# A change to a kernel

A Trainium2 kernel in raw Bass. Each change is traced through the code before it is run; then its result is given, and at the end why.

## The inputs

From the reference program:

~~~python
D_MODEL = 1024
BATCH = 1
SEQ = 512
DEPTH = 1
DEC_BATCH = 1
DEC_SEQ = 64
PAST_LEN = 512
CHUNK = 64
Q_BLOCK = 128
EPS = 1e-6
R_HEADS = 4
R_DK = 128
R_DV = 2 * R_DK
ROPE_BASE = 10000.0
D_HEADS = 4
D_DH = 128
D_DV = 2 * D_DH
R_QK_W = R_HEADS * R_DK
R_V_W = R_HEADS * R_DV
D_QK_W = D_HEADS * 2 * D_DH
D_V_W = D_HEADS * D_DV
SPLITS = (R_QK_W, R_QK_W, R_V_W, R_V_W, D_QK_W, D_QK_W, D_V_W, D_MODEL, D_MODEL)
SPLIT_POINTS = tuple(int(s) for s in np.cumsum(SPLITS)[:-1])
IN_W = int(sum(SPLITS))
N_GROUPS = 4
EXP_PER_GROUP = 4
N_EXPERTS = N_GROUPS * EXP_PER_GROUP
TOP_K = 2
D_FF = 512
kernel_name = "hybrid_retention_diffattn_hmoe_stream_step"
F32 = jnp.float32
_drawn_inputs = setup_inputs
def setup_inputs(seed: int = 0) -> dict:
    key = jax.random.key(seed)
    ks = jax.random.split(key, 32)
    nrm = lambda k, shape, scale: jax.random.normal(k, shape, F32) * scale
    gain = lambda k, shape: 1.0 + 0.02 * jax.random.normal(k, shape, F32)
    L = DEPTH
    return {
        "x_prompt": nrm(ks[0], (BATCH, SEQ, D_MODEL), 1.0),
        "x_sample": nrm(ks[1], (DEC_BATCH, DEC_SEQ, D_MODEL), 1.0),
        "cache_k": nrm(ks[2], (L, DEC_BATCH, PAST_LEN, D_HEADS, 2 * D_DH), 1.0),
        "cache_v": nrm(ks[3], (L, DEC_BATCH, PAST_LEN, D_HEADS, D_DV), 1.0),
        "state_ret": nrm(ks[4], (L, DEC_BATCH, R_HEADS, R_DK, R_DV), 1.0),
        "g_mix": gain(ks[5], (L, D_MODEL)),
        "w_in": nrm(ks[6], (L, D_MODEL, IN_W), D_MODEL ** -0.5),
        "g_q": gain(ks[7], (L, D_DH)),
        "g_k": gain(ks[8], (L, D_DH)),
        "lambda_q1": nrm(ks[9], (L, D_DH), 0.1),
        "lambda_k1": nrm(ks[10], (L, D_DH), 0.1),
        "lambda_q2": nrm(ks[11], (L, D_DH), 0.1),
        "lambda_k2": nrm(ks[12], (L, D_DH), 0.1),
        "g_ret": gain(ks[13], (L, R_DV)),
        "w_ret_o": nrm(ks[14], (L, R_V_W, D_MODEL), R_V_W ** -0.5),
        "g_sub": gain(ks[15], (L, D_DV)),
        "w_diff_o": nrm(ks[16], (L, D_V_W, D_MODEL), D_V_W ** -0.5),
        "w_out": nrm(ks[17], (L, D_MODEL, D_MODEL), D_MODEL ** -0.5),
        "g_ffn": gain(ks[18], (L, D_MODEL)),
        "w_group": nrm(ks[19], (L, D_MODEL, N_GROUPS), D_MODEL ** -0.5),
        "b_group": nrm(ks[20], (L, N_GROUPS), 0.01),
        "w_expert": nrm(ks[21], (L, D_MODEL, N_EXPERTS), D_MODEL ** -0.5),
        "b_expert": nrm(ks[22], (L, N_EXPERTS), 0.01),
        "w_gate": nrm(ks[23], (L, N_EXPERTS, D_MODEL, D_FF), D_MODEL ** -0.5),
        "w_up": nrm(ks[24], (L, N_EXPERTS, D_MODEL, D_FF), D_MODEL ** -0.5),
        "w_down": nrm(ks[25], (L, N_EXPERTS, D_FF, D_MODEL), D_FF ** -0.5),
    }
def setup_inputs(seed=0):
    import zlib
    import numpy as np
    out = dict(_drawn_inputs(seed))
    spreads = {}
    factors = {'g_k': 2.703,
     'g_ret': 2.899,
     'g_sub': 7.526,
     'b_group': 18.273,
     'b_expert': 16.227,
     'g_ffn': 3.097}
    for name, (base, spread) in spreads.items():
        noise = np.random.default_rng([zlib.crc32(name.encode()), seed]).standard_normal(out[name].shape)
        drawn = base * np.exp(spread * noise) if base else spread * noise
        out[name] = __import__('jax').numpy.asarray(drawn.astype(out[name].dtype))
    for name, factor in factors.items():
        out[name] = (out[name] * factor).astype(out[name].dtype)
    return out
~~~

## The kernel

This version passes the check below. Parts that the changes do not touch are left out, as marked.

~~~python
import math
import numpy as np
import concourse.bass as bass
from concourse import mybir
P = 128
D_MODEL = 1024
PROMPT = 512
SAMPLE = 64
PAST = 512
CHUNK = 64
TT = 5
PT = PROMPT // P
ROWS = TT * P
REAL = PROMPT + SAMPLE
EPS = 1e-6
H = 4
DK = 128
DV = 256
IN_W = 8192
KC = D_MODEL // P
COLS = 512
# ... lines 22 to 30 left out
BLK = 2048
# ... lines 32 to 36 left out
PURE = 8
BPC = D_MODEL * COLS // P // BLK
N0 = CHUNKS * BPC
EB = 6
PASS_BLOCKS = EB * NE
UNITS = H * TT
# ... lines 43 to 49 stand in the diff
BY_PRODUCT = 3
FIRST_PARTS = ((0, 1), (1, 2), (2, 4), (4, 6), (6, 8))
SECTION = [("k", 4096, 0), ("k", 4608, 512), ("q", 3072, 0), ("q", 3584, 512), ("rq", 0, 0), ("rk", 512, 0),
           ("v", 5120, 0), ("v", 5632, 512), ("rv", 1024, 0), ("rv", 1536, 512), ("gd", 7168, 0), ("gd", 7680, 512),
           ("rg", 2048, 0), ("rg", 2560, 512), ("gr", 6144, 0), ("gr", 6656, 512)]
DVE_CHUNKS = [c for c, (kind, _, _) in enumerate(SECTION) if kind in ("k", "q", "rq", "rk")]
GAMMA = [1.0 - 2.0 ** (-5.0 - h) for h in range(H)]
def shape_constants():
# ... lines 58 to 81 left out
    ret = np.concatenate([dec.reshape(P, -1), inter.reshape(P, -1), wk.reshape(P, -1)], axis=1).astype(f)
# ... lines 83 to 86 left out
        self.eng, self.sem, self.n, self.base = eng, sem, 0, 0
# ... lines 88 to 91 left out
def build(nc, a, o):
# ... lines 93 to 95 left out
    end = [0]
    def at(name, shape, dt, offset):
        size = (2 if dt == mybir.dt.bfloat16 else 4) * int(np.prod(shape[1:]))
        end[0] = offset + (size + 31) // 32 * 32
        assert end[0] <= nc.sbuf_top, (name, end[0])
        return nc.alloc_sbuf_tensor_at(name, shape, dt, offset=offset)
    def after(name, shape, dt):
        return at(name, shape, dt, end[0])
# ... lines 104 to 121 left out
    end[0] = GSUB + 4 * (DV + 2 * DK)
# ... lines 123 to 133 left out
    X = end[0]
    stage_at = [X + 10240, X + 20480, X]
    stage = [at(f"stage{i}", [P, TT, COLS], f32, stage_at[i]) for i in range(3)]
# ... lines 137 to 139 left out
    warm = at("warm", [P, COLS], bf16, X + 51200)
    gmix_col = at("gmix_col", [P, KC], f32, X + 59392)
    sq_x = at("sq_x", [P, D_MODEL], f32, X + 98304)
    rot = at("rot", [P, 4, TT, DK // 2], f32, X + 77312)
# ... lines 144 to 152 stand in the diff
    vc_tok, vc_hi = after("vc_tok", [P, PT, DV], f32), after("vc_hi", [P, PT, DV], f32r)
    vc_lo = at("vc_lo", [P, PT, DV], f32r, X + 69120)
    end[0] = X + 77312
    kT1, qT1 = after("kT1", [P, 2, KEYS], f32), after("qT1", [P, 2, ROWS], f32)
    kT, qT = (kT0, kT1), (qT0, qT1)
# ... lines 158 to 165 left out
    kw = after("kw", [P, TT, DK], f32)
    q_int = after("q_int", [P, TT, P], f32)
# ... lines 168 to 180 stand in the diff
    gate_at = [X + 45056, X + 58880, X, X + 30720, X + 98304]
    gate = [at(f"gate{i}", [P, TT, COLS], f32, gate_at[i]) for i in range(5)]
    res0 = [at("res00", [P, COLS], f32, X + 53248), at("res01", [P, COLS], f32, X + 67072)]
# ... lines 184 to 234 left out
    assert end[0] <= X + 58880
    ps = nc.alloc_psum_tensor("ps", [P, 8, COLS], f32)
# ... lines 237 to 243 stand in the diff
    x_slots = scratch("x_slots", PAD + 2 * P, XW)
    y_dram = o["y"]
    def tiles(ap, c0, c1, t0=0, t1=TT):
        return ap[t0 * P:t1 * P, c0:c1].rearrange("(t p) c -> p t c", p=P)
    def sem(name):
        return nc.alloc_semaphore(name)
    raw_full = [sem(f"raw_full{s}") for s in range(RAW)]
    hi_ready, lo_ready, blocks_used = sem("hi_ready"), sem("lo_ready"), sem("blocks_used")
    gmix_in, ident_in, gen_in, x_scaled = sem("gmix_in"), sem("ident_in"), sem("gen_in"), sem("x_scaled")
# ... lines 253 to 257 left out
    x_padded, x_squared, ms_ready, rms_ready = sem("x_padded"), sem("x_squared"), sem("ms_ready"), sem("rms_ready")
    shi_ready, slo_ready = sem("shi_ready"), sem("slo_ready")
    act_step, dve_step, pool_step = sem("act_step"), sem("dve_step"), sem("pool_step")
    fold_ready, folded = sem("fold_ready"), sem("folded")
# ... lines 262 to 268 stand in the diff
    lam_dots, lam_exps = sem("lam_dots"), sem("lam_exps")
    scores_ready, max_ready, exp_ready = sem("scores_ready"), sem("max_ready"), sem("exp_ready")
    mix_ready = sem("mix_ready")
    av_ready, o_squared, o_copied = sem("av_ready"), sem("o_squared"), sem("o_copied")
    rqk_in = [sem("rqk_in0"), sem("rqk_in1")]
    rv_in = [sem("rv_in0"), sem("rv_in1")]
    st_loaded = sem("st_loaded")
    s_ready, s_decayed, kw_ready, qint_ready = sem("s_ready"), sem("s_decayed"), sem("kw_ready"), sem("qint_ready")
# ... lines 277 to 295 left out
    def chunk_block(n):
        c, half = divmod(n, BPC)
        if c < IN_CHUNKS:
            w, c0 = a["w_in"][0], SECTION[c][1]
        else:
            p, j = divmod(c - IN_CHUNKS, 2)
            w, c0 = a[("w_diff_o", "w_ret_o", "w_out")[p]][0], j * COLS
# ... lines 303 to 327 left out
    def dense_hi(act, n):
        act.wait_ge(raw_full[dense_raw(n)], 16 * (n // WR + 1 if n < LAST else 1))
        if n >= LAST:
            act.wait_ge(p_evacuated, TT * (3 + n - LAST))
        elif n >= WR:
            act.wait_ge(blocks_used, n - WR + 1)
        nc.scalar.copy(hi_slots[dense_hi_at(n)], raw_slots[dense_raw(n)]).then_inc(hi_ready, 1)
# ... lines 335 to 364 left out
    def wait_product(eng, ready, chunks_before, c, t):
        if t < TT - 1:
            eng.wait_ge(ready, (TT - 1) * (c - chunks_before) + t + 1)
        else:
            eng.wait_ge(blocks_used, BPC * (c + 1))
    def out_unit(x, t):
        return TT * x + t if x < 4 else 4 * TT + 2 * ORDER.index(t) + x - 4
    def wait_out(eng, x, t):
        if x < 4:
            wait_product(eng, p_ready, IN_CHUNKS, IN_CHUNKS + x, t)
        elif t != ORDER[-1]:
            eng.wait_ge(p_ready, 4 * (TT - 1) + 2 * ORDER.index(t) + x - 3)
        else:
            eng.wait_ge(blocks_used, BPC * (IN_CHUNKS + x + 1))
    def x2_done(t):
        return out_unit(5, t) + 1
    def product(out, s_h, s_l, w_h, w_l, first, last):
# ... lines 382 to 398 stand in the diff
    def values_split(h, t):
        return (TT + PT) * h + sum(len(V_TILES[k]) for k in range(t + 1))
    def value_parts(h, t, cached):
        if cached:
# ... lines 403 to 409 stand in the diff
        return (t + 1) * P if t < PT else PAST + SAMPLE
# ... lines 411 to 434 left out
    def _(sp):
        def dense_load(n):
            if n == LAST:
                sp.wait_ge(state_stored, 32 * H)
            elif n > LAST:
                sp.wait_ge(src_ready, 2 * TT)
            elif n >= WR:
                sp.wait_ge(blocks_used, n - WR + 1)
            sp.dma_start(raw_slots[dense_raw(n)].rearrange("p (k c) -> p k c", k=4), chunk_block(n))\
                .then_inc(raw_full[dense_raw(n)], 16)
        def load_x(t):
            sp.dma_start(x_tok[:, t, :], a["x_prompt"][0, t * P:(t + 1) * P, :]).then_inc(x_in[t], 16)
        for i, (k0, k1) in enumerate(FIRST_PARTS):
            sp.dma_start(xT[:, k0:k1, :], a["x_T"][k0 * P:k1 * P, :].rearrange("(k p) c -> p k c", p=P))\
                .then_inc(xT_in[i], 16)
            if i == 0:
                sp.dma_start(gmix_col[:, :], a["g_mix_col"]).then_inc(gmix_in, 16)
# ... lines 452 to 457 left out
            load_x(t)
# ... lines 459 to 466 stand in the diff
                sp.dma_start(x_slots[e * CAP:(e + EPG) * CAP, :].rearrange("(e c) x -> c e x", e=EPG)[0:P, :, :],
                             a["c_empty"][g % 2].unsqueeze(1).to_broadcast([P, EPG, XW])).then_inc(slots_empty, 16)
            elif g == NG:
                both = a["c_empty"].rearrange("s p x -> (s p) x")
                sp.dma_start(x_slots[PAD:PAD + 2 * P, :], both).then_inc(slots_empty, 16)
                sp.dma_start(y_dram[SINK:SINK + 2 * P, :], both[:, 0:D_MODEL]).then_inc(y_init, 16)
        def expert_load(j, i, q, e, kind, part):
            m = expert_block(i, q)
            if j is None and m < RAW:
                if m < 2:
                    sp.wait_ge(p_evacuated, TT * (m + 1))
                elif m < WR:
                    sp.wait_ge(blocks_used, LAST - 2)
                elif m < SPL:
                    sp.wait_ge(blocks_used, LAST - 1 + m - WR)
                elif m == SPL:
                    sp.wait_ge(y_init, 16 * TT)
                    sp.wait_ge(sample_kept, 16)
                    sp.wait_ge(row_ready, TT)
                    sp.wait_ge(x_loaded[1], 16)
# ... lines 487 to 491 left out
            if kind == "w_down":
                src = w[e, part * 256:(part + 1) * 256, :].rearrange("(p k) c -> p k c", p=P)
                dst = raw_of(i, q).rearrange("p (k c) -> p k c", k=2)
            else:
                src = w[e, part * 512:(part + 1) * 512, :].rearrange("(p k) c -> p k c", p=P)
# ... lines 497 to 513 left out
        sp.wait_ge(npass_ready, 1)
# ... lines 515 to 518 left out
        sp.wait_ge(y_half_landed, 16)
        for k in range(2):
            sp.wait_ge(y_scattered[k], 16 * (NE // 2))
    @block.gpsimd
    def _(pool):
        own = Steps(pool, pool_step)
        dma = pool.dma_start
# ... lines 526 to 529 left out
        dma(gret[:, :], a["g_ret"][0].partition_broadcast(P)).then_inc(rot_in, 16)
# ... lines 531 to 551 stand in the diff
            dma(v_tok[0:SAMPLE, h % 2, PT, :], z["v"][PROMPT:REAL, lo:up]).then_inc(v_in[h % 2], 16)
# ... lines 553 to 559 stand in the diff
        def load_state(h):
# ... lines 561 to 565 left out
        def load_gate(kind, half, i):
            c0 = half * COLS
            dma(gate[i][:, :, :], tiles(z[kind], c0, c0 + COLS)).then_inc(gate_in[i], 16)
        def load_residual(t):
            if t == 0:
                for k in range(2):
                    dma(res0[k][:, :], a["x_prompt"][0, 0:P, k * COLS:(k + 1) * COLS]).then_inc(res_in[0], 16)
            elif t < PT:
                dma(rows_out[:, t, 0:D_MODEL], a["x_prompt"][0, t * P:(t + 1) * P, :]).then_inc(res_in[t], 16)
            else:
# ... lines 576 to 583 stand in the diff
            if c in DVE_CHUNKS:
# ... lines 585 to 618 stand in the diff
                            pool.wait_ge(stage_stored[s], stored(PURE - 1, s))
                    else:
                        pool.wait_ge(av_ready, TT * h)
                        load_cached_values(h)
# ... lines 623 to 630 stand in the diff
                    dma(decay[:, :, :], c_ret[:, 0:H * P].rearrange("p (h c) -> p h c", h=H)).then_inc(ret_in, 16)
# ... lines 632 to 640 left out
            else:
                r = g - UNITS
                h = r // TT
                if r == 1:
# ... lines 645 to 653 stand in the diff
                    load_state(h)
                    if h + 1 < H:
                        load_ret_values(h + 1)
# ... lines 657 to 663 stand in the diff
            kind, _, c0 = SECTION[c]
            pool.wait_ge(z_evacuated, u + 1)
            dma(z[kind][t * P:(t + 1) * P, c0:c0 + COLS], ring[:, t, :]).then_inc(ring_stored[t], 16)
        pool.wait_ge(state_evacuated, UNITS)
        for k in range(TT):
            pool.wait_ge(ring_stored[k], 16 * (14 - PURE))
        load_gate("rg", 1, 3)
        for k in range(TT):
            pool.wait_ge(ring_stored[k], 16 * (IN_CHUNKS - PURE))
        load_gate("rg", 0, 2)
        load_gate("gd", 1, 1)
        pool.wait_ge(ro_squared, UNITS)
# ... lines 676 to 767 left out
    def _(act):
# ... lines 769 to 790 left out
        def source_hi(s, t, halves=(0, 1)):
            rows = P if t < PT else SAMPLE
            for half in halves:
# ... lines 794 to 797 left out
                c0 = source_column(s, t, half)
# ... lines 799 to 822 left out
        act.wait_ge(x_squared, TT)
        act.wait_ge(x_scaled, 1)
        def evacuate_z(c, t):
            u = TT * c + t
            kind = SECTION[c][0]
            func = {"rg": ACT.Silu, "gr": ACT.Sigmoid}.get(kind, ACT.Copy)
            wait_product(act, z_ready, 0, c, t)
            if c < PURE:
# ... lines 831 to 840 stand in the diff
                nc.scalar.activation(dst[:, t, :], ps[:, z_bank(u), :], func,
# ... lines 842 to 849 left out
        def evacuate(key, pairs):
            act.wait_ge(tr_ready, small_n[key] + 1)
            for n, (dst, src) in enumerate(pairs):
                ins = nc.scalar.copy(dst, src)
                if n == len(pairs) - 1:
                    ins.then_inc(tr_evacuated, 1)
# ... lines 856 to 871 stand in the diff
            evacuate(key, [(aT_hi[:, 0:n, :], small_bank(key)[:, 0:n * P].rearrange("p (k c) -> p k c", k=n))])
# ... lines 873 to 886 stand in the diff
            if u:
                act.wait_ge(o_squared, u)
            nc.scalar.activation(sq_att[:, :], od[:, t, h * DV:(h + 1) * DV], ACT.Square,
# ... lines 890 to 902 left out
        def root_x2(t):
            rows = slice(0, P if t < PT else SAMPLE)
            act.wait_ge(x2_squared, ORDER.index(t) + 1)
            nc.scalar.activation(x2_rms[rows, 0, t:t + 1], stat[rows, 0, t, 0:1], ACT.Sqrt, scale=1.0 / D_MODEL,
                                 bias=eps[rows, 0:1]).then_inc(x2_rooted, 1)
        def exps(t):
            rows = slice(0, P if t < PT else SAMPLE)
            act.wait_ge(top_ready, ORDER.index(t) + 1)
# ... lines 911 to 917 left out
        for c in range(PURE):
            kind = SECTION[c][0]
            for t in range(TT):
# ... lines 921 to 935 stand in the diff
        def values_hi(h, t):
# ... lines 937 to 939 left out
            for k, cached in V_TILES[t]:
# ... lines 941 to 944 left out
                src, hi, _ = value_parts(h, k, cached)
                nc.scalar.copy(hi, src).then_inc(vhi_ready, 1)
        for g in range(UNITS):
            h, t = divmod(g, TT)
# ... lines 949 to 956 stand in the diff
                nc.scalar.activation(prob[:, m, 0:width], scores_view(g)[:, m, :], ACT.Exp,
# ... lines 958 to 970 stand in the diff
            if g >= 2:
                square_o(g - 2)
        for r in range(UNITS):
            h, t = divmod(r, TT)
# ... lines 975 to 983 stand in the diff
                root()
            if r == UNITS - 1:
# ... lines 986 to 1110 left out
    def _(dve):
# ... lines 1112 to 1158 left out
        dve.wait_ge(x_squared, TT)
# ... lines 1160 to 1168 left out
        def normed_heads(c):
            heads = stage[c % 3][:, :, :].rearrange("p t (h c) -> p (t h) c", h=4)
            gain = gk if SECTION[c][0] == "k" else gq
            take_root()
            rstd = stat[:, 3, :, :].rearrange("p t (h o) -> p (t h) o", o=1).to_broadcast([P, TT * H, DK])
# ... lines 1174 to 1179 stand in the diff
            v.tensor_reduce(lam[:, 0:2], lam_in[:, 0::2, :], AX.X, ALU.add).then_inc(lam_dots, 1)
            dve.wait_ge(lam_exps, 1)
            own(v.tensor_tensor(lam[:, 0:1], lam[:, 2:3], lam[:, 3:4], ALU.subtract))
            own(v.tensor_scalar(lam[:, 1:2], lam[:, 0:1], LAM_INIT, None, ALU.add))
        for c, (kind, _, _) in enumerate(SECTION[0:PURE]):
            zc = stage[c % 3][:, :, :]
            if c in DVE_CHUNKS[1:]:
                dve.wait_ge(z_staged, DVE_CHUNKS.index(c))
            if c == PURE - 1:
                lambdas()
            for t in range(TT):
# ... lines 1191 to 1197 left out
                if kind in ("rq", "rk"):
# ... lines 1199 to 1213 left out
                    else:
                        last.then_inc(z_staged, 1)
                if c and t in (1, 2):
                    dense_lo(dve, 2 * c + 1 + t)
# ... lines 1218 to 1223 stand in the diff
            p1, p2 = prob[:, 0, 0:width], prob[:, 1, 0:width]
            own(v.reciprocal(coef[:, u, :], sums[:, u, :]))
# ... lines 1226 to 1228 left out
        def mixed_low(u):
            for k in range(mix_uses(u)):
                key = ("mix", u, k)
                dve.wait_ge(tr_evacuated, small_n[key] + 1)
                n, bank = min(u % TT + 1, PT), small_bank(key)
                if k == 0:
                    v.tensor_tensor(aT_lo[:, 0:n, :], bank[:, 0:n * P].rearrange("p (k c) -> p k c", k=n),
                                    aT_hi[:, 0:n, :].bitcast(f32), ALU.subtract).then_inc(mix_low, 1)
                else:
                    v.tensor_tensor(aT_lo[0:SAMPLE, PT, :], bank[0:SAMPLE, 0:P],
                                    aT_hi[0:SAMPLE, PT, :].bitcast(f32), ALU.subtract).then_inc(mix_low, 1)
        def values_lo(h, t):
            for n, (k, cached) in enumerate(V_TILES[t]):
                dve.wait_ge(vhi_ready, values_split(h, t) - len(V_TILES[t]) + n + 1)
                src, hi, lo = value_parts(h, k, cached)
                v.tensor_tensor(lo, src, hi.bitcast(f32), ALU.subtract).then_inc(vlo_ready, 1)
# ... lines 1245 to 1268 left out
        def head_norm(dst, t, gain):
            for h in range(H):
                part = dst[:, t, h * DV:(h + 1) * DV]
# ... lines 1272 to 1296 left out
        mixed_low(UNITS - 1)
        dve.wait_ge(ret_in, 48)
        for r in range(UNITS):
# ... lines 1300 to 1314 stand in the diff
                                ALU.mult).then_inc(kw_ready, 1)
            if t in (1, 2):
                dense_lo(dve, 2 * c + 1 + t)
            if r == 2:
                dve.wait_ge(o_squared, UNITS)
                ask_root(stat[:, 0, :, :], DV)
            if r == 3:
                take_root()
                own(v.tensor_scalar(stat[:, 3, :, :], stat[:, 3, :, :], 1.0 - LAM_INIT, None, ALU.mult))
                dve.wait_ge(o_copied, UNITS)
# ... lines 1325 to 1331 left out
            v.tensor_copy(ro[:, t, h * DV:(h + 1) * DV], ps[:, 7, 0:DV]).then_inc(ro_copied, 1)
# ... lines 1333 to 1339 left out
        def gated_ro(t):
            for ins in head_norm(ro, t, gret):
                own(ins)
            for k in range(2):
                dve.wait_ge(gate_in[2 + k], 16)
                part = ro[:, t, k * COLS:(k + 1) * COLS]
# ... lines 1346 to 1543 left out
        before = [own.n]
# ... lines 1545 to 1572 left out
        before[0] = own.n
# ... lines 1574 to 1578 left out
    def _(pe):
        mm, transpose = nc.tensor.matmul, nc.tensor.transpose
        def source(s, t, src, halves=(0, 1)):
# ... lines 1582 to 1588 stand in the diff
                    col = (4 * half + k) * P
                    last = transpose(ps[:, source_bank(u), k * P:(k + 1) * P], src[:, col:col + P], ident)
                last.then_inc(src_transposed, 1)
        def dense(s, c, t, ready, within=None):
# ... lines 1593 to 1604 left out
            bank, rows = ps[:, z_bank(u), :], slice(t * P, (t + 1) * P)
            for k in range(KC):
                half, kk = divmod(k, 4)
                n, cols = BPC * c + half, slice(kk * COLS, (kk + 1) * COLS)
# ... lines 1609 to 1621 left out
                last.then_inc(ready, 1)
# ... lines 1623 to 1631 stand in the diff
                last = transpose(out(bank), src, ident[0:rows, 0:rows])
# ... lines 1633 to 1664 stand in the diff
            for m in range(2):
                q = qT[hb][:, m, t * P:(t + 1) * P]
# ... lines 1667 to 1669 left out
                else:
                    first, width = base + m * (PAST + SAMPLE), PAST + SAMPLE
                    cut = COLS - first % COLS
                    mm(psf[:, first:first + cut], q, kT[hb][:, m, PROMPT:PROMPT + cut], start=True, stop=True)
                    last = mm(psf[:, first + cut:first + width], q, kT[hb][:, m, PROMPT + cut:KEYS],
                              start=True, stop=True)
# ... lines 1676 to 1681 stand in the diff
            if u % TT == PT:
                transposes(("mix", u, 1), [(lambda b: b[0:SAMPLE, 0:P], mixed[:, PAST:PAST + SAMPLE])])
        def weighted_values(u):
# ... lines 1685 to 1688 left out
            pe.wait_ge(mix_low, mixes.index(("mix", u, mix_uses(u) - 1)) + 1)
            out = ps[:, 7, 0:DV]
            if ut < PT:
                for k in range(ut + 1):
                    _, v_h, v_l = value_parts(uh, k, 0)
                    last = product(out, aT_hi[:, k, :], aT_lo[:, k, :], v_h, v_l, k == 0, k == ut)
            else:
                for k in range(PT):
                    _, v_h, v_l = value_parts(uh, k, 1)
                    product(out, aT_hi[:, k, :], aT_lo[:, k, :], v_h, v_l, k == 0, False)
                _, v_h, v_l = value_parts(uh, PT, 0)
                last = product(out, aT_hi[0:SAMPLE, PT, :], aT_lo[0:SAMPLE, PT, :], v_h, v_l, False, True)
            last.then_inc(av_ready, 1)
        def first_chunk():
            def rows(t):
                return slice(t * P, (t + 1) * P)
            for i, (k0, k1) in enumerate(FIRST_PARTS):
                pe.wait_ge(*first_count(i, hi_early, hi_ready))
                for k in range(k0, k1):
                    half, cols = k // 4, slice(k % 4 * COLS, (k % 4 + 1) * COLS)
# ... lines 1709 to 1725 left out
        for k in range(10):
# ... lines 1727 to 1738 stand in the diff
            h, t = divmod(g, TT)
# ... lines 1740 to 1762 stand in the diff
            hb = h % 2
            if t == 0:
                pe.wait_ge(rv_in[hb], 16 * (h // 2 + 1))
            pe.wait_ge(s_decayed, r + 1)
            if r == 0:
                pe.wait_ge(o_copied, UNITS)
# ... lines 1769 to 1772 left out
            if t:
                pe.wait_ge(qint_ready, h + 1)
# ... lines 1775 to 1780 left out
        def tile_state(r):
# ... lines 1782 to 1785 left out
            rows, cols = (P, slice(0, DV)) if t < PT else (SAMPLE, slice(DV, 2 * DV))
# ... lines 1787 to 1791 left out
        for r in range(UNITS):
            h, t = divmod(r, TT)
# ... lines 1794 to 1801 stand in the diff
            ret_out(r)
# ... lines 1803 to 1922 left out
        def down(j, i, e, q0, first=False, between=False):
# ... lines 1924 to 1926 left out
            for b in range(2):
                q = q0 + b
                pe.wait_ge(lo_ready, number(j, i, q) + 1)
                for kk in range(2):
                    for c in range(2):
                        k, cols = 2 * b + kk, slice((2 * kk + c) * COLS, (2 * kk + c + 1) * COLS)
# ... lines 1933 to 1937 left out
        def down_by_halves(j, e):
# ... lines 1939 to 1941 left out
            for c in range(2):
                for k in range(FK):
                    q, cols = k // 2, slice((2 * (k % 2) + c) * COLS, (2 * (k % 2) + c + 1) * COLS)
# ... lines 1945 to 1972 left out
        with pe.If(passes > 1):
            with pe.Fori(1, passes) as j:
# ... lines 1975 to 1981 stand in the diff
_OUTS = {"y": (SINK + 2 * P, D_MODEL), "k_new": (REAL, D_MODEL), "v_new": (REAL, D_MODEL),
         "s_prompt": (H, DK, DV), "s_sample": (H, DK, DV)}
# ... lines 1984 to 2002 left out
~~~

## The check

Each version is built for the chip and then run in the instruction-level simulator with its race detector on. The run must end, and the outputs must be finite and agree with the reference within bounds. A version can fail by a data race, a semaphore race, a deadlock, NaN or inf, wrong values, a read of memory that it has not written, or a refusal by the build. The simulator fills memory that was never written with NaN and refuses most reads of bytes that still belong to an earlier tile. The race detector takes semaphore waits and drains, with what follows from them, as order. Queue order serves between TensorE's matmuls and transposes, except in the row-tile case below; on another engine it does not order a compute instruction's write after an earlier compute instruction's read, whatever the distance. It also counts as data races, when nothing orders them, two engines on one PSUM bank and 32-partition quadrant, reads included; two matmuls from different row tiles of one tiling mode into one bank and quadrant; and two Pool instructions in which different Q7 cores both read or both write the same 16 partitions, the cores being counted from each operand's start partition. A wait on an engine's compute instruction covers its earlier compute instructions. Most reads of SBUF or PSUM bytes last written under another tensor's name are refused, padding included.

## Change 1, to the kernel above

~~~diff
--- before.py
+++ after.py
@@ -43,7 +43,9 @@
 KEYS = PROMPT + PAST + SAMPLE
 SC = DK ** -0.5
 NEG = -1e30
-HEAD_USES = 5
+BLOCK = 32
+STRIPS = P // BLOCK
+TURNED = 16 * STRIPS * TT
 LAM_INIT = 0.8 - 0.6 * math.exp(0.0)
 SINK = ROWS
 FILL_AT = 6
@@ -144,9 +146,8 @@
     rot_tmp = after("rot_tmp", [P, 4, H, DK // 2], f32)
     sq_tmp = after("sq_tmp", [P, COLS], f32)
     od = at("od", [P, TT, D_MODEL], f32, X + 10240)
-    k_tok = at("k_tok", [P, TT, DV], f32, X + 30720)
-    q_tok = at("q_tok", [P, TT, DV], f32, X + 39936)
-    kT0, qT0 = after("kT0", [P, 2, KEYS], f32), after("qT0", [P, 2, ROWS], f32)
+    turned = [at("turned0", [P, TT, COLS], f32, X + 30720), at("turned1", [P, TT, COLS], f32, X + 58880)]
+    kT0, qT0 = at("kT0", [P, 2, KEYS], f32, X + 45056), after("qT0", [P, 2, ROWS], f32)
     assert end[0] == X + 58880
     v_tok = after("v_tok", [P, 2, TT, DV], f32)
     v_lo = at("v_lo", [P, 2, TT, DV], f32r, X + 58880)
@@ -168,13 +169,11 @@
     state = after("state", [P, DV], f32)
     sT = after("sT", [P, 2, P], f32)
     assert end[0] <= X + 45056
-    rq_tok = at("rq_tok", [P, 2, TT, DK], f32, X + 45056)
+    rqT = at("rqT", [P, 2, ROWS], f32, X + 45056)
     rk_tok = after("rk_tok", [P, 2, TT, DK], f32)
-    rqT = after("rqT", [P, ROWS], f32)
     sq_ret = after("sq_ret", [P, DV], f32)
-    assert end[0] <= X + 58880
+    rkT = (after("rkT0", [P, ROWS], f32), at("rkT1", [P, ROWS], f32, X + 107008))
     rv_tok = v_tok
-    rkT = at("rkT", [P, ROWS], f32, X + 107008)
     st_in = at("st_in", [P, DV], f32, X + 71680)
     st_out = at("st_out", [P, 2, DV], f32, X + 73216)
     ro = at("ro", [P, TT, D_MODEL], f32, X + 77312)
@@ -237,7 +236,9 @@
     psf = ps[:, :, :].rearrange("p b c -> p (b c)")
     def scratch(name, rows, cols):
         return nc.dram_tensor(name, (rows, cols), f32, kind="Internal").ap()
-    z = {"q": scratch("z_q", ROWS, D_MODEL), "rq": scratch("z_rq", ROWS, COLS), "rk": scratch("z_rk", ROWS, COLS),
+    zT = {"k": scratch("zT_k", D_MODEL, ROWS), "q": scratch("zT_q", D_MODEL, ROWS),
+          "rq": scratch("zT_rq", COLS, ROWS), "rk": scratch("zT_rk", COLS, ROWS)}
+    z = {"rk": scratch("z_rk", ROWS, COLS),
          "rv": scratch("z_rv", ROWS, D_MODEL), "rg": scratch("z_rg", ROWS, D_MODEL),
          "gr": scratch("z_gr", ROWS, D_MODEL), "gd": scratch("z_gd", ROWS, D_MODEL),
          "k": o["k_new"], "v": o["v_new"]}
@@ -262,7 +263,8 @@
     z_ready, z_evacuated, z_staged = sem("z_ready"), sem("z_evacuated"), sem("z_staged")
     stage_stored = [sem(f"stage_stored{i}") for i in range(3)]
     ring_stored = [sem(f"ring_stored{t}") for t in range(TT)]
-    kq_in, kq_rest_in, kc_in, lam_loaded = sem("kq_in"), sem("kq_rest_in"), sem("kc_in"), sem("lam_loaded")
+    z_turned, turned_stored = sem("z_turned"), [sem("turned_stored0"), sem("turned_stored1")]
+    kq_in, lam_loaded = [sem("kq_in0"), sem("kq_in1")], sem("lam_loaded")
     v_in, vc_in = [sem("v_in0"), sem("v_in1")], sem("vc_in")
     vhi_ready, vlo_ready, mix_low = sem("vhi_ready"), sem("vlo_ready"), sem("mix_low")
     tr_ready, tr_evacuated = sem("tr_ready"), sem("tr_evacuated")
@@ -382,17 +384,8 @@
         nc.tensor.matmul(out, s_h, w_h, start=first, stop=False)
         nc.tensor.matmul(out, s_l, w_h, start=False, stop=False)
         return nc.tensor.matmul(out, s_h, w_l, start=False, stop=last)
-    HEAD_AT = {1: (0, 1), 2: (2, 3), 3: (4,)}
-    FIRST_HEAD = ((0, 1), (2, 3), (4,))
-    small = [("head", 0, k) for k in range(HEAD_USES)]
-    for g_ in range(UNITS + TT * (H - 1)):
-        if 1 <= g_ <= UNITS:
-            small += [("mix", g_ - 1, k) for k in range(2 if (g_ - 1) % TT == PT else 1)]
-        if g_ < UNITS - TT:
-            small += [("head", g_ // TT + 1, k) for k in HEAD_AT.get(g_ % TT, ())]
-        if g_ >= UNITS - 1 and g_ % TT == PT:
-            small += [("ret", (g_ - UNITS + 1) // TT, k) for k in range(3)]
-    small_n = {key: n for n, key in enumerate(small)}
+    mixes = [("mix", u, k) for u in range(UNITS) for k in range(2 if u % TT == PT else 1)]
+    small_n = {key: n for n, key in enumerate(mixes)}
     def small_bank(key):
         return ps[:, 5 + small_n[key] % 2, :]
     V_TILES = (((0, 0),), ((1, 0),), ((2, 0), (0, 1)), ((3, 0), (1, 1)), ((4, 0), (2, 1), (3, 1)))
@@ -403,7 +396,6 @@
             return vc_tok[:, t, :], vc_hi[:, t, :], vc_lo[:, t, :]
         rows = slice(0, P if t < PT else SAMPLE)
         return v_tok[rows, h % 2, t, :], v_hi[rows, t, :], v_lo[rows, h % 2, t, :]
-    mixes = [key for key in small if key[0] == "mix"]
     def mix_uses(u):
         return 2 if u % TT == PT else 1
     def unit_width(t):
@@ -459,8 +451,19 @@
         sp.dma_start(x_tok[0:SAMPLE, PT, :], a["x_sample"][0]).then_inc(x_in[PT], 16)
         sp.dma_start(ident, a["c_gen"][:, 0:P]).then_inc(ident_in, 16)
         sp.dma_start(gen[:, P:], a["c_gen"][:, P:]).then_inc(gen_in, 16)
+        def store_turned(c):
+            i = DVE_CHUNKS.index(c)
+            kind, _, c0 = SECTION[c]
+            sp.wait_ge(z_turned, i + 1)
+            for q in range(STRIPS):
+                columns = zT[kind][c0:c0 + COLS, :].rearrange("(j a) (t q b) -> q a t j b", a=BLOCK, q=STRIPS, b=BLOCK)
+                blocks = turned[i % 2][q * BLOCK:(q + 1) * BLOCK, :, :].rearrange("a t (j b) -> a t j b", b=BLOCK)
+                for t in range(TT):
+                    sp.dma_start(columns[q][:, t], blocks[:, t]).then_inc(turned_stored[i % 2], 16)
         for n in range(4, N0):
             dense_load(n)
+            if n % BPC == 1 and n // BPC - 3 in DVE_CHUNKS:
+                store_turned(n // BPC - 3)
             g = n - FILL_AT
             if 0 <= g < NG:
                 e = EPG * g
@@ -531,21 +534,13 @@
         dma(gsub[:, :], a["g_sub"][0].partition_broadcast(P)).then_inc(rot_in, 16)
         dma(r_bias[:, 0:NG], a["b_group"][0].partition_broadcast(P)).then_inc(rot_in, 16)
         dma(r_bias[:, NG:NG + NE], a["b_expert"][0].partition_broadcast(P)).then_inc(rot_in, 16)
-        def load_prompt_keys(h):
-            dma(k_tok[:, 0:PT, :], tiles(z["k"], h * DV, (h + 1) * DV, 0, PT)).then_inc(kq_in, 16)
-        def load_cached_keys(h):
-            dma(kT[h % 2][:, :, PROMPT:PROMPT + PAST], a["cache_kT"][h]).then_inc(kc_in, 16)
-        def load_prompt_queries(h):
-            dma(q_tok[:, 0:PT, :], tiles(z["q"], h * DV, (h + 1) * DV, 0, PT)).then_inc(kq_in, 16)
-        def load_sample_keys(h):
-            lo, up = h * DV, (h + 1) * DV
-            dma(k_tok[0:SAMPLE, PT, :], z["k"][PROMPT:REAL, lo:up]).then_inc(kq_rest_in, 16)
-            dma(q_tok[:, PT, :], z["q"][PROMPT:ROWS, lo:up]).then_inc(kq_rest_in, 16)
         def load_keys(h):
-            load_prompt_keys(h)
-            load_cached_keys(h)
-            load_prompt_queries(h)
-            load_sample_keys(h)
+            def heads(kind, t0, t1):
+                return zT[kind][h * DV:(h + 1) * DV, t0:t1].rearrange("(m p) t -> p m t", p=P)
+            dma(kT[h % 2][:, :, 0:PROMPT], heads("k", 0, PROMPT)).then_inc(kq_in[h % 2], 16)
+            dma(kT[h % 2][:, :, PROMPT + PAST:KEYS], heads("k", PROMPT, REAL)).then_inc(kq_in[h % 2], 16)
+            dma(kT[h % 2][:, :, PROMPT:PROMPT + PAST], a["cache_kT"][h]).then_inc(kq_in[h % 2], 16)
+            dma(qT[h % 2][:, :, :], heads("q", 0, ROWS)).then_inc(kq_in[h % 2], 16)
         def load_values(h):
             lo, up = h * DV, (h + 1) * DV
             dma(v_tok[:, h % 2, 0:PT, :], tiles(z["v"], lo, up, 0, PT)).then_inc(v_in[h % 2], 16)
@@ -553,7 +548,8 @@
         def load_cached_values(h):
             dma(vc_tok[:, :, :], a["cache_v"][0, 0, :, h, :].rearrange("(t p) c -> p t c", p=P)).then_inc(vc_in, 16)
         def load_ret_keys(h):
-            dma(rq_tok[:, h % 2, :, :], tiles(z["rq"], h * DK, (h + 1) * DK)).then_inc(rqk_in[h % 2], 16)
+            dma(rqT[:, h % 2, :], zT["rq"][h * DK:(h + 1) * DK, :]).then_inc(rqk_in[h % 2], 16)
+            dma(rkT[h % 2][:, :], zT["rk"][h * DK:(h + 1) * DK, :]).then_inc(rqk_in[h % 2], 16)
             dma(rk_tok[:, h % 2, :, :], tiles(z["rk"], h * DK, (h + 1) * DK)).then_inc(rqk_in[h % 2], 16)
         def load_ret_values(h):
             dma(rv_tok[:, h % 2, :, :], tiles(z["rv"], h * DV, (h + 1) * DV)).then_inc(rv_in[h % 2], 16)
@@ -576,8 +572,8 @@
                 dma(rows_out[0:SAMPLE, t, 0:D_MODEL], a["x_sample"][0]).then_inc(res_in[t], 16)
         for c, (kind, _, c0) in enumerate(SECTION[0:PURE]):
             if c == PURE - 1:
-                pool.wait_ge(tr_evacuated, small_n["head", 0, HEAD_USES - 1] + 1)
                 load_keys(1)
+                pool.wait_ge(turned_stored[1], 3 * TURNED)
                 pool.wait_ge(stage_stored[0], stored(PURE - 2, 0))
                 load_values(0)
                 load_cached_values(0)
@@ -585,34 +581,29 @@
                 pool.wait_ge(z_staged, DVE_CHUNKS.index(c) + 1)
             else:
                 pool.wait_ge(z_evacuated, TT * (c + 1))
-            if kind in "kv":
+            if kind in ("q", "rq"):
+                pass
+            elif kind in "kv":
                 dma(tiles(z[kind], c0, c0 + COLS, 0, PT), stage[c % 3][:, 0:PT, :]).then_inc(stage_stored[c % 3], 16)
                 dma(z[kind][PROMPT:REAL, c0:c0 + COLS], stage[c % 3][0:SAMPLE, PT, :])\
                     .then_inc(stage_stored[c % 3], 16)
             else:
                 dma(tiles(z[kind], c0, c0 + COLS), stage[c % 3][:, :, :]).then_inc(stage_stored[c % 3], 16)
             if c == 4:
-                for s in range(3):
-                    pool.wait_ge(stage_stored[s], stored(3, s))
-                load_keys(0)
                 for n, name in enumerate(("lambda_q1", "lambda_k1", "lambda_q2", "lambda_k2")):
                     dma(lam_in[:, n, :], a[name][0].partition_broadcast(P)).then_inc(lam_loaded, 16)
+            if c == 5:
+                for n in range(2):
+                    pool.wait_ge(turned_stored[n], 2 * TURNED)
+                load_keys(0)
         for u in range(TT * PURE, TT * IN_CHUNKS):
             c, t = divmod(u, TT)
             g = u - TT * PURE
             h = g // TT
             if g < UNITS:
-                if t == 2 and h + 2 < H:
-                    pool.wait_ge(tr_evacuated, small_n["head", h + 1, 1] + 1)
-                    load_prompt_keys(h + 2)
-                if t == 3 and h + 2 < H:
-                    pool.wait_ge(tr_evacuated, small_n["head", h + 1, 3] + 1)
-                    load_prompt_queries(h + 2)
                 if t == PT and h + 2 < H:
-                    pool.wait_ge(tr_evacuated, small_n["head", h + 1, HEAD_USES - 1] + 1)
-                    load_sample_keys(h + 2)
                     pool.wait_ge(scores_ready, TT * (h + 1))
-                    load_cached_keys(h + 2)
+                    load_keys(h + 2)
                 if t == 1:
                     if h == 0:
                         for s in range(3):
@@ -623,8 +614,10 @@
                     if h + 1 < H:
                         load_values(h + 1)
                 if g == 15:
-                    pool.wait_ge(tr_evacuated, small_n["head", H - 1, HEAD_USES - 1] + 1)
                     pool.wait_ge(scores_ready, 15)
+                    for n in range(2):
+                        pool.wait_ge(turned_stored[n], 3 * TURNED)
+                    pool.wait_ge(stage_stored[2], stored(PURE - 1, 2))
                     c_ret = a["c_ret"]
                     load_ret_keys(0)
                     load_ret_keys(1)
@@ -645,9 +638,10 @@
                     pool.wait_ge(av_ready, UNITS)
                     load_state(0)
                     load_ret_values(1)
-                if r in (2, 7):
+                if t == PT and h + 2 < H:
                     pool.wait_ge(kw_ready, h + 1)
-                    pool.wait_ge(tr_evacuated, small_n["ret", h, 2] + 1)
+                    pool.wait_ge(qint_ready, h + 1)
+                    pool.wait_ge(s_ready, TT * (h + 1))
                     load_ret_keys(h + 2)
                 if t == 0 and h >= 1:
                     pool.wait_ge(state_evacuated, TT * h)
@@ -657,7 +651,7 @@
                     store_states(h - 1)
                 if r == 17:
                     pool.wait_ge(kw_ready, H)
-                    pool.wait_ge(tr_evacuated, small_n["ret", H - 1, 2] + 1)
+                    pool.wait_ge(s_ready, 18)
                     for k in range(TT):
                         pool.wait_ge(ring_stored[k], 16 * (14 - PURE))
                     load_gate("gd", 0, 0)
@@ -831,10 +825,12 @@
                 dst = stage[c % 3]
                 if t == 0 and c >= 3:
                     act.wait_ge(stage_stored[c % 3], stored(c - 3, c % 3))
+                    act.wait_ge(z_turned, DVE_CHUNKS.index(c - 3) + 1)
             else:
                 dst = ring
                 if c == PURE:
                     act.wait_ge(stage_stored[2], stored(PURE - 1, 2))
+                    act.wait_ge(z_turned, len(DVE_CHUNKS))
                 else:
                     act.wait_ge(ring_stored[t], 16 * (c - PURE))
             if t < PT:
@@ -856,16 +852,6 @@
                 else:
                     ins.then_inc(act_step, 1)
                     own.n += 1
-        def head_part(h, k):
-            hb, key = h % 2, ("head", h, k)
-            bank = small_bank(key)
-            if k < 4:
-                part, m = divmod(k, 2)
-                evacuate(key, [((kT, qT)[part][hb][:, m, 0:PROMPT], bank)])
-            else:
-                evacuate(key, [(kT[hb][:, :, PROMPT + PAST:KEYS],
-                                bank[:, 0:2 * SAMPLE].rearrange("p (m c) -> p m c", m=2)),
-                               (qT[hb][:, :, PROMPT:ROWS], bank[:, P:3 * P].rearrange("p (m c) -> p m c", m=2))])
         def mixed_part(u):
             n = min(u % TT + 1, PT)
             key = ("mix", u, 0)
@@ -873,14 +859,6 @@
             if u % TT == PT:
                 key = ("mix", u, 1)
                 evacuate(key, [(aT_hi[0:SAMPLE, PT, :], small_bank(key)[0:SAMPLE, 0:P])])
-        def ret_prompt(h):
-            if h:
-                act.wait_ge(qint_ready, h)
-            evacuate(("ret", h, 0), [(rqT[:, 0:PROMPT], small_bank(("ret", h, 0)))])
-            evacuate(("ret", h, 1), [(rkT[:, 0:PROMPT], small_bank(("ret", h, 1)))])
-        def ret_sample(h):
-            bank = small_bank(("ret", h, 2))
-            evacuate(("ret", h, 2), [(rqT[:, PROMPT:ROWS], bank[:, 0:P]), (rkT[:, PROMPT:ROWS], bank[:, P:2 * P])])
         def square_o(u):
             h, t = divmod(u, TT)
             act.wait_ge(o_copied, u + 1)
@@ -921,15 +899,8 @@
                 if c == PURE - 1 and t == 1:
                     act.wait_ge(lam_dots, 1)
                     nc.scalar.activation(lam[:, 2:4], lam[:, 0:2], ACT.Exp).then_inc(lam_exps, 1)
-                if c == PURE - 2 and t >= 2:
-                    for k in FIRST_HEAD[t - 2]:
-                        if k == 0:
-                            act.wait_ge(x_squared, TT)
-                        head_part(0, k)
-                    if t == 2:
-                        dense_hi(act, 2 * c + 2)
                 evacuate_z(c, t)
-                if c and (t == 2 or t == 1 and c != PURE - 2):
+                if c and t in (1, 2):
                     dense_hi(act, 2 * c + 1 + t)
             if kind in ("k", "q"):
                 root()
@@ -949,8 +920,6 @@
             c = PURE + h
             if g >= 1:
                 mixed_part(g - 1)
-            if g == UNITS - 1:
-                ret_prompt(0)
             act.wait_ge(max_ready, g + 1)
             width = unit_width(t)
             for m in range(2):
@@ -958,13 +927,6 @@
                                      bias=neg_max[:, g, m:m + 1], scale=SC,
                                      accum_out=sums[:, g, m:m + 1]).then_inc(exp_ready, 1)
             values_hi(h, t)
-            if h + 1 < H:
-                for k in HEAD_AT.get(t, ()):
-                    if h == 0 and k == 0:
-                        act.wait_ge(z_staged, len(DVE_CHUNKS))
-                    head_part(h + 1, k)
-            if g == UNITS - 1:
-                ret_sample(0)
             if t in (1, 2):
                 dense_hi(act, 2 * c + 1 + t)
             evacuate_z(c, t)
@@ -975,9 +937,6 @@
             c = PURE + H + h
             if r == 0:
                 mixed_part(UNITS - 1)
-            if t == PT and h + 1 < H:
-                ret_prompt(h + 1)
-                ret_sample(h + 1)
             if t in (1, 2):
                 dense_hi(act, 2 * c + 1 + t)
             if r == 2:
@@ -1174,6 +1133,12 @@
             own(v.tensor_tensor(heads, heads, rstd, ALU.mult))
             v.tensor_tensor(heads, heads, gain[:, :].unsqueeze(1).to_broadcast([P, TT * H, DK]),
                             ALU.mult).then_inc(z_staged, 1)
+        def turn(c):
+            i = DVE_CHUNKS.index(c)
+            dve.wait_ge(z_staged, i + 1)
+            if i >= 2:
+                dve.wait_ge(turned_stored[i % 2], i // 2 * TURNED)
+            v.transpose(turned[i % 2][:, :, :], stage[c % 3][:, :, :]).then_inc(z_turned, 1)
         def lambdas():
             dve.wait_ge(lam_loaded, 64)
             own(v.tensor_tensor(lam_in[:, 0::2, :], lam_in[:, 0::2, :], lam_in[:, 1::2, :], ALU.mult))
@@ -1218,6 +1183,8 @@
             if kind in ("k", "q"):
                 ask_root(stat[:, 0, :, :], DK)
                 normed_heads(c)
+            if c in DVE_CHUNKS:
+                turn(c)
         def mixed(u):
             width = unit_width(u % TT)
             dve.wait_ge(exp_ready, 2 * (u + 1))
@@ -1300,15 +1267,14 @@
             h, t = divmod(r, TT)
             c = PURE + H + h
             if t == 0:
-                dve.wait_ge(tr_evacuated, small_n["ret", h, 2] + 1)
-                v.tensor_tensor(q_int[:, 1:TT, :], rqT[:, P:ROWS].rearrange("p (t c) -> p t c", c=P),
+                dve.wait_ge(rqk_in[h % 2], 48 * (h // 2 + 1))
+                v.tensor_tensor(q_int[:, 1:TT, :], rqT[:, h % 2, P:ROWS].rearrange("p (t c) -> p t c", c=P),
                                 inter[:, h, :].unsqueeze(1).to_broadcast([P, PT, P]), ALU.mult).then_inc(qint_ready, 1)
             rows = P if t < PT else SAMPLE
             dve.wait_ge(s_ready, r + 1)
             v.tensor_tensor(sT[0:rows, r % 2, :], ps[0:rows, 2 + r % 2, 0:P], decay[0:rows, h, :], ALU.mult)\
                 .then_inc(s_decayed, 1)
             if t == 0:
-                dve.wait_ge(rqk_in[h % 2], 32 * (h // 2 + 1))
                 if h:
                     dve.wait_ge(state_ready, TT * h)
                 v.tensor_tensor(kw[:, :, :], rk_tok[:, h % 2, :, :], wk[:, :, h:h + 1].to_broadcast([P, TT, DK]),
@@ -1582,7 +1548,7 @@
             for half in halves:
                 u = source_unit(s, t) + half
                 if u == 0:
-                    pe.wait_ge(tr_evacuated, len(small))
+                    pe.wait_ge(tr_evacuated, len(mixes))
                 if u >= 2:
                     pe.wait_ge(slo_ready, u - 1)
                 for k in range(4):
@@ -1623,9 +1589,7 @@
         def transposes(key, parts):
             if small_n[key] >= 2:
                 pe.wait_ge(tr_evacuated, small_n[key] - 1)
-                ahead = small[small_n[key] - 2]
-                if ahead in mixes:
-                    pe.wait_ge(mix_low, mixes.index(ahead) + 1)
+                pe.wait_ge(mix_low, small_n[key] - 1)
             bank = small_bank(key)
             for out, src in parts:
                 rows = src.shape[0]
@@ -1633,32 +1597,11 @@
             last.then_inc(tr_ready, 1)
         def four(tile_of):
             return [(lambda bank, t=t: bank[:, t * P:(t + 1) * P], tile_of(t)) for t in range(PT)]
-        def head_part(h, k):
-            if k == 0:
-                pe.wait_ge(kq_in, 32 * (h + 1))
-            if k == HEAD_USES - 1:
-                pe.wait_ge(kq_rest_in, 32 * (h + 1))
-            if k < 4:
-                part, m = divmod(k, 2)
-                cols = slice(m * DK, (m + 1) * DK)
-                transposes(("head", h, k), four(lambda t: (k_tok, q_tok)[part][:, t, cols]))
-            else:
-                transposes(("head", h, k), [(lambda b, m=m: b[:, m * SAMPLE:(m + 1) * SAMPLE],
-                                             k_tok[0:SAMPLE, PT, m * DK:(m + 1) * DK]) for m in range(2)] +
-                           [(lambda b, m=m: b[:, (m + 1) * P:(m + 2) * P],
-                             q_tok[:, PT, m * DK:(m + 1) * DK]) for m in range(2)])
-        def ret_part(h):
-            pe.wait_ge(rqk_in[h % 2], 32 * (h // 2 + 1))
-            for k, parts in enumerate(([(rq_tok, t) for t in range(PT)], [(rk_tok, t) for t in range(PT)],
-                                       [(rq_tok, PT), (rk_tok, PT)])):
-                transposes(("ret", h, k), [(lambda b, n=n: b[:, n * P:(n + 1) * P], src[:, h % 2, t, :])
-                                           for n, (src, t) in enumerate(parts)])
         def scores(g):
             h, t = divmod(g, TT)
             hb, width = h % 2, unit_width(t)
-            pe.wait_ge(tr_evacuated, small_n["head", h, HEAD_USES - 1] + 1)
-            if t == PT:
-                pe.wait_ge(kc_in, 16 * (h + 1))
+            if t == 0:
+                pe.wait_ge(kq_in[hb], 64 * (h // 2 + 1))
             if g:
                 pe.wait_ge(exp_ready, 2 * g)
             base = 2 * COLS
@@ -1676,6 +1619,8 @@
             last.then_inc(scores_ready, 1)
         def transposed_mix(u):
             mixed = prob[:, 0, :]
+            if u == 0:
+                pe.wait_ge(ident_in, 16)
             pe.wait_ge(mix_ready, u + 1)
             n = min(u % TT + 1, PT)
             transposes(("mix", u, 0), four(lambda k: mixed[:, k * P:(k + 1) * P])[0:n])
@@ -1727,12 +1672,7 @@
             mm(ps[:, 7, :], warm[:, 0:P], warm[:, :], start=True, stop=True)
         first_chunk()
         for c in range(PURE):
-            if c == PURE - 2:
-                pe.wait_ge(ident_in, 16)
             for t in range(TT):
-                if c == PURE - 2 and t >= 2:
-                    for k in FIRST_HEAD[t - 2]:
-                        head_part(0, k)
                 if c:
                     dense(0, c, t, z_ready)
         for g in range(UNITS):
@@ -1740,23 +1680,19 @@
             if g >= 1:
                 transposed_mix(g - 1)
             scores(g)
-            if h + 1 < H:
-                for k in HEAD_AT.get(t, ()):
-                    head_part(h + 1, k)
-            if g == UNITS - 1:
-                ret_part(0)
             dense(0, PURE + h, t, z_ready)
             if g >= 1:
                 weighted_values(g - 1)
         def ret_scores(r):
             h, t = divmod(r, TT)
-            pe.wait_ge(tr_evacuated, small_n["ret", h, 2] + 1)
+            if t == 0:
+                pe.wait_ge(rqk_in[h % 2], 48 * (h // 2 + 1))
             if r < 2:
                 pe.wait_ge(exp_ready, 2 * UNITS)
             else:
                 pe.wait_ge(s_decayed, r - 1)
             rows = P if t < PT else SAMPLE
-            mm(ps[0:rows, 2 + r % 2, 0:P], rkT[:, t * P:t * P + rows], rqT[:, t * P:(t + 1) * P],
+            mm(ps[0:rows, 2 + r % 2, 0:P], rkT[h % 2][:, t * P:t * P + rows], rqT[:, h % 2, t * P:(t + 1) * P],
                start=True, stop=True).then_inc(s_ready, 1)
         def ret_out(r):
             h, t = divmod(r, TT)
@@ -1794,8 +1730,6 @@
             if r == 0:
                 transposed_mix(UNITS - 1)
             ret_scores(r)
-            if t == PT and h + 1 < H:
-                ret_part(h + 1)
             dense(0, PURE + H + h, t, z_ready)
             if r == 0:
                 weighted_values(UNITS - 1)
@@ -1975,7 +1909,7 @@
                 expert_pass(j)
     block.__exit__(None, None, None)
 def stored(c, s):
-    return sum(32 if SECTION[k][0] in ("k", "v") else 16 for k in range(min(c + 1, PURE)) if k % 3 == s)
+    return sum({"k": 32, "v": 32, "rk": 16}.get(SECTION[k][0], 0) for k in range(min(c + 1, PURE)) if k % 3 == s)
 _INS = ["x_prompt", "x_sample", "cache_v", "state_ret", "w_in", "g_q", "g_k", "lambda_q1",
         "lambda_k1", "lambda_q2", "lambda_k2", "g_ret", "w_ret_o", "g_sub", "w_diff_o", "w_out", "g_ffn", "w_group",
         "b_group", "w_expert", "b_expert", "w_gate", "w_up", "w_down"]
~~~

### Trace

1. The diff, in order.
 - Constants: `HEAD_USES` goes; `BLOCK` 32, `STRIPS` 4 and `TURNED` = 16*4*5 = 320 arrive.
 - SBUF: `k_tok`/`q_tok` go; `turned0` at X+30720, `turned1` at X+58880; `rqT` doubled at X+45056; `rkT` becomes two buffers.
 - DRAM: `zT` scratch for k, q, rq, rk; `z` loses q and rq.
 - Semaphores: `z_turned`, `turned_stored[2]`, `kq_in[2]`; `kq_rest_in`, `kc_in` go.
 - `small` shrinks to `mixes`, which now holds only the mix transposes.
 - SP: `store_turned`. Pool: `load_keys`, `load_ret_keys`, new waits at c=5, c=7, t==PT, g==15, r==17.
 - ACT: transposed-key evacuations go, `z_turned` waits arrive. DVE: `turn`, q_int from DMA-loaded `rqT`. PE: key and retention transposes go; waits on `kq_in`, `rqk_in`.
 - `stored` counts q and rq as 0.

2. Block transpose layout. `v.transpose(turned, stage)` works in 32×32 blocks, which is what the Trainium skill's VectorE page states for this engine, SBUF to SBUF. So turned[32q+a, t, 32j+b] = stage[32q+b, t, 32j+a]. The store sends that to zT row c0+32j+a, column 128t+32q+b. The pattern "(j a) (t q b) -> q a t j b" puts `columns[q][:, t]` as [a, j, b], and `blocks[:, t]` is [a, j, b] too. Feature and token land correctly. Partition slices are in dim 0, as the DMA needs.

3. Does `turned_stored` ever mix two rounds? Each `store_turned` posts 20 DMAs × 16 = 320. `turned[0]` serves i=0, 2, 4. turn(2) waits 320 and turn(4) waits 640, so round i+2 is issued only when round i has landed in full. The DVE itself holds back `z_turned`, on which SP waits. No mixing.

4. Can SP block the DVE? BPC = 1024*512/128/2048 = 2, so the store of chunk c comes after `dense_load(2c+7)`: n=7 for c=0, n=17 for c=5. turn(c) ends the DVE's chunk c, which needs lows up to block 2c+3. Those loads precede. turn(4) waits on the store of c=2, at n=11, placed before n=15. Nothing on this path waits for a load behind the store. Closed, with `WR` itself among the left-out lines.

5. Stage reuse. `evacuate_z(c)` for c=3..7 waits `z_turned` index(c-3)+1, so the turn has read the stage. `stored` gives 0 for c=5 (q only on stage 2), 32 for c=6 and 32 for c=7 on the k pieces. Ring's first use waits stage 2's 16 for rk and `z_turned` 6. Each read has its wait.

6. Early overlap. `turned0` is first written by the DVE after `dve.wait_ge(x_squared, TT)`, and the old ACT wait on `x_squared` guarded the old write of `kT0`. `gmix_col` at X+59392 lies inside `turned1`; the first write there is turn(1), behind z_staged 2, which follows ACT evacuations that come after `act.wait_ge(x_scaled, 1)`. `warm` at X+51200 lies in `kT0`; load_keys(0) comes after 2*320 on both stores, a chain that began with PE's first chunk.

7. Keys. load_keys(0) at c=5 waits for i=0..3, which are all of k and q. `kT0` takes 2*1088*4 = 8704 bytes to X+53760, and `qT0` 5120 to X+58880, matching the assert. load_keys(1) at c=7 writes `kT1`, X+77312 on, over `rot` and `rot_tmp`; Pool passed z_staged 6 at c=5, after the last rotation. `kq_in` is 4*16 = 64 per head, and scores wait 64*(h//2+1): 64, 64, 128, 128. load_keys(h+2) waits scores_ready 5(h+1), so every read of that slot is over.

8. `v_tok` lies on `turned1`. load_values(0) waits 3*320 on `turned_stored[1]`, which covers the last read. At g=15 both buffers are awaited at 960 before decay and its neighbours at X+30720 are loaded. Closed.

9. Retention buffers in bytes: `rqT` 2*640*4 = 5120, X+45056 to X+50176; `rk_tok` 5120, to X+55296; `sq_ret` 1024, to X+56320; `rkT0` 2560, to X+58880. No overlap among them. load_ret_keys(0) and (1) at g=15 wait scores_ready 15, so heads 0 and 2 are finished with `kT0`/`qT0`. Three DMAs give 48, and both PE and DVE wait 48*(h//2+1). For `rkT1` at X+107008 the neighbours at g=15 are in left-out lines.

10. Refill at t==PT, h=0 and 1: kw_ready h+1, qint_ready h+1, s_ready 5(h+1). The readers of slot h%2 are kw (rk_tok), q_int (rqT) and all five score matmuls (rqT, rkT). All are covered.

11. Who next writes X+45056? `gate[0]` is [P, 5, 512] f32, X+45056 to X+55296. Before, `rq_tok` and `rk_tok` filled exactly that range and `rqT` started at X+55296, beyond it. Now `rqT` and `rk_tok` are inside. The load is issued at r == 17: `pool.wait_ge(kw_ready, H)`, `pool.wait_ge(s_ready, 18)`, five ring waits, `load_gate("gd", 0, 0)`.

12. Does `s_ready` 18 cover the last read of `rqT`? `ret_scores(r)` increments by 1 for r=0..19, so 18 means r=0..17. Head 3 is r=15..19, and r=18, 19 still read `rqT[:, h % 2, t * P:(t + 1) * P]` with h%2=1, t=3 and 4: columns 384 to 639, at X+45056+2560+1536 = X+49152 up to X+50176. That lies in gate[0]'s t=2 slab (X+49152 to X+51200).

13. Does another wait order those two reads? The ring waits ask 16*(14-8) = 96, the stores of chunks 8 to 13, while r=17 is chunk 15, t=2. Pool's last `z_evacuated` wait before this is for r=16. `kw_ready` 4 fires at head 3's t=0 work. None needs ret_scores(18), which PE issues after dense of r=17. On the PE side, ret_scores(18) waits `s_decayed` 17 and nothing from Pool's gate load. So a DMA write and PE reads of the same bytes are unordered in both directions. The Trainium skill's DMA page leaves the completion semaphore as the order an author has; a queue elsewhere gives none here.

14. The remaining lines of that stretch: `rkT0` (X+56320 on) is outside gate[0] and gate[1] at X+58880. Head 3's `rkT1` is not in gate[0]. The mix counting, with `mix_low` in step with `mixes`, keeps `transposes` two banks apart: key n waits tr_evacuated n-1 and mix_low n-1, that is keys 0..n-2. Closed.

15. Weighing. Layout, counts and early overlaps hold on the printed lines. The gate load over `rqT` with two score matmuls outstanding is missing an order on every schedule; the values might or might not be spoiled, but the detector sees the unordered pair. The forecast is a data race between the load of `gate0` and the reads of `rqT` by the scores of r=18 and 19.

Verdict before the run: it fails with a data race (chance of passing: 4 in 100).

### Result

The version failed with a data race.

~~~text
RaceCondition: Single-core race (core 0)
READ(rqT_110) without proper synchronization with prior op WRITE(gate0_118) that updates gate_in0 to 16, but this READ only waited on gate_in0 >= 0. The prior op is SDMA packets on SWDGE queue 0 (qPoolDynamic) engines 0,1,2,3,4,5,6,7,8,9,10,11,12,13,14,15 (#114 on engine 0).
Prior Instruction I-1238 :  PL DMACopy wait:S[ring_stored4]>=96 out=[dt.float32@gate0_118_set:[[2560, 128], [512, 5], [1, 512]]] in=[dt.float32@z_gd_set:[[1024, 128], [131072, 5], [1, 512]]] queue=qPoolDynamic mode=Copy oob_is_err=True cce_op=AluOpType.bypass single_packet=False ant_dge_precooked=False  update:S[gate_in0]+=16
Current Instruction I-9737 :  PE Matmult wait:S[s_decayed]>=17 out=[dt.float32@ps_set+1024:[[4096, 128], [1, 128]]] in=[dt.float32@rqT_110_set+1024:[[1280, 128], [1, 128]], dt.float32@rkT1_114_set+384:[[640, 128], [1, 128]]] start_tensor_calc=True stop_tensor_calc=True tile_size=(128, 128) tile_position=(0, 0)  update:S[s_ready]++1
~~~

## Trying a fix

Steps 11 to 13 found this. `gate0_118` is `load_gate("gd", 0, 0)`, I-1238, sent after `ring_stored4` >= 96. I-9737, waiting for `s_decayed` >= 17, is the score matmul of r = 18, reading `rqT_110` and `rkT1_114` at column 384. The order owed is `s_ready` 20, since r = 19 reads `rqT` too.

~~~diff
--- before.py
+++ after.py
@@ -650,7 +650,7 @@
                         load_ret_values(h + 1)
                     store_states(h - 1)
-                if r == 17:
+                if r == UNITS - 1:
                     pool.wait_ge(kw_ready, H)
-                    pool.wait_ge(s_ready, 18)
+                    pool.wait_ge(s_ready, UNITS)
                     for k in range(TT):
                         pool.wait_ge(ring_stored[k], 16 * (14 - PURE))
~~~

`s_ready` 20 covers every score matmul, so all reads of `rqT` precede the load. Placed at r = 19, the wait holds back no ring store of r = 17 or 18. The ring waits for 96 stay exact, because ACT awaited 96 before each store of chunk 14 could follow. The risks are a left-out DVE wait on `gate_in[0]` before its last decay, which would deadlock, and a later left-out tenant of `rkT0` or `sq_ret`. Chance of passing: 82 in 100.

The patched version passed the check.

The pass confirms that `s_ready` 20 before the load closes the race; the patched version was not run on a chip. The patch cures the fault and keeps the new layout. The gate load is now sent at r = 19, after the last score, instead of at r = 17. The `q_int` reads of `rqT` by the Vector engine are ordered before the load too, since `kw_ready` 4 covers them. Moving the block from r == 17 was not tested apart from the new count.

## Why change 1 failed

The deciding rule is that a DMA may overwrite bytes that a compute engine reads only when semaphore waits or drains, directly or through a chain, order the DMA after the last of those reads. Before the change, `rqT` lay beyond `gate[0]`, and the wait on `tr_evacuated` for `("ret", H - 1, 2)` covered the transposes that read `rq_tok`. A chip would be exposed too: the Trainium skill's architecture page says that the engines synchronize only through semaphores, and none tied the load to the last two scores.

The trace in hindsight. Steps 11 to 13 decided it: the new address, the two scores beyond 18, and the absence of another wait. Step 5 mentions "32 for c=6 and 32 for c=7 on the k pieces"; these are the counts that the evacuations of c=6 and c=7 wait for, and they come from the k stores of chunks 0 and 1 on stages 0 and 1, so the step stands. The overlap findings of steps 6 and 8 are supported by the pass of the patched version, which keeps `turned`, `kT0` and their waits. Step 9 left `rkT1`'s neighbours at X+107008 open; that placement also stands in the patched version. Steps 4 and 9 rested partly on left-out lines.

To carry over. When buffers are rearranged inside a region that a later DMA overwrites, match each new byte range to the overwriting load and check that its wait count covers the last reader of those bytes, here 20 scores against a wait of 18.
